# A change to a kernel

A Trainium2 kernel in Tile for eight cores. Each change is traced through the code before it is run; then its result is given, and at the end why.

## The inputs

From the reference program:

~~~python
D_MODEL = 1024
BATCH = 1
SEQ = 1024
DEPTH = 1
EPS = 1e-6
SC_WIDTH = 1024
SC_CONV_WIDTH = 3
SSM_D_INNER = 1024
SSM_HEADDIM = 64
SSM_HEADS = SSM_D_INNER // SSM_HEADDIM
SSM_GROUPS = 4
SSM_HPG = SSM_HEADS // SSM_GROUPS
SSM_STATE = 128
SSM_CONV_WIDTH = 4
SSM_CHUNK = 128
SSM_CONV_DIM = SSM_D_INNER + 2 * SSM_GROUPS * SSM_STATE
GLA_HEADS = 4
GLA_KEY_DIM = D_MODEL // 2
GLA_VAL_DIM = D_MODEL
GLA_HEAD_K = GLA_KEY_DIM // GLA_HEADS
GLA_HEAD_V = GLA_VAL_DIM // GLA_HEADS
GLA_GATE_RANK = 16
GLA_GATE_NORMALIZER = 16.0
GLA_CHUNK = 64
N_BRANCHES = 3
D_FF = 4 * D_MODEL
SPLIT_SIZES = (
    SC_WIDTH, SC_WIDTH, SC_WIDTH,
    SSM_D_INNER, SSM_CONV_DIM, SSM_HEADS,
    GLA_KEY_DIM, GLA_KEY_DIM, GLA_VAL_DIM, GLA_VAL_DIM, GLA_GATE_RANK,
    N_BRANCHES * D_MODEL,
)
IN_WIDTH = 12320
kernel_name = "hybrid_conv_ssd_gla_block"
_drawn_inputs = setup_float32
def setup_float32(seed: int = 0) -> dict:
    key = jax.random.key(0)
    ks = jax.random.split(key, 24)
    f32 = jnp.float32
    def nrm(k, shape, scale):
        return jax.random.normal(k, shape, f32) * scale
    dt0 = jnp.exp(jax.random.uniform(ks[7], (DEPTH, SSM_HEADS), f32, math.log(1e-3), math.log(1e-1)))
    return {
        "x": nrm(ks[0], (BATCH, SEQ, D_MODEL), 1.0),
        "norm_mix_w": 1.0 + nrm(ks[1], (DEPTH, D_MODEL), 0.02),
        "w_in": nrm(ks[2], (DEPTH, D_MODEL, IN_WIDTH), D_MODEL ** -0.5),
        "conv_a_w": nrm(ks[3], (DEPTH, SC_CONV_WIDTH, SC_WIDTH), SC_CONV_WIDTH ** -0.5),
        "w_out_a": nrm(ks[4], (DEPTH, SC_WIDTH, D_MODEL), SC_WIDTH ** -0.5),
        "ssm_conv_w": nrm(ks[5], (DEPTH, SSM_CONV_WIDTH, SSM_CONV_DIM), SSM_CONV_WIDTH ** -0.5),
        "ssm_conv_b": nrm(ks[6], (DEPTH, SSM_CONV_DIM), 0.02),
        "ssm_dt_bias": dt0 + jnp.log(-jnp.expm1(-dt0)),
        "ssm_a_log": jnp.log(jax.random.uniform(ks[8], (DEPTH, SSM_HEADS), f32, 1.0, 16.0)),
        "ssm_d": 1.0 + nrm(ks[9], (DEPTH, SSM_HEADS), 0.1),
        "ssm_norm_w": 1.0 + nrm(ks[10], (DEPTH, SSM_D_INNER), 0.02),
        "w_out_ssm": nrm(ks[11], (DEPTH, SSM_D_INNER, D_MODEL), SSM_D_INNER ** -0.5),
        "gla_w_gk2": nrm(ks[12], (DEPTH, GLA_GATE_RANK, GLA_KEY_DIM), GLA_GATE_RANK ** -0.5),
        "gla_b_gk": nrm(ks[13], (DEPTH, GLA_KEY_DIM), 0.1),
        "gla_norm_w": 1.0 + nrm(ks[14], (DEPTH, GLA_HEAD_V), 0.02),
        "w_out_gla": nrm(ks[15], (DEPTH, GLA_VAL_DIM, D_MODEL), GLA_VAL_DIM ** -0.5),
        "w_o": nrm(ks[16], (DEPTH, D_MODEL, D_MODEL), D_MODEL ** -0.5),
        "norm_mlp_w": 1.0 + nrm(ks[17], (DEPTH, D_MODEL), 0.02),
        "w_mlp_up": nrm(ks[18], (DEPTH, D_MODEL, D_FF), D_MODEL ** -0.5),
        "w_mlp_down": nrm(ks[19], (DEPTH, D_FF, D_MODEL), D_FF ** -0.5),
        "norm_f_w": 1.0 + nrm(ks[20], (D_MODEL,), 0.02),
    }
def setup_float32(seed=0):
    import zlib
    import numpy as np
    out = dict(_drawn_inputs(seed))
    spreads = {}
    factors = {'ssm_conv_b': 4.13,
     'ssm_norm_w': 6.615,
     'gla_b_gk': 4.717,
     'gla_norm_w': 8.0,
     'norm_mlp_w': 3.618,
     'norm_f_w': 2.96}
    for name, (base, spread) in spreads.items():
        noise = np.random.default_rng([zlib.crc32(name.encode()), seed]).standard_normal(out[name].shape)
        drawn = base * np.exp(spread * noise) if base else spread * noise
        out[name] = __import__('jax').numpy.asarray(drawn.astype(out[name].dtype))
    for name, factor in factors.items():
        out[name] = (out[name] * factor).astype(out[name].dtype)
    return out
def setup_inputs():
    return {k: jnp.asarray(v).astype(jnp.bfloat16) for k, v in setup_float32(0).items()}
~~~

## The kernel

This version passes the check below. Parts that the changes do not touch are left out, as marked.

~~~python
from concourse import mybir
import concourse.bass as bass
from concourse.masks import make_identity
from concourse.replica_groups import CoreAddress, get_dma_mask_from_physical, logical_to_physical_core_id
F32, BF = mybir.dt.float32, mybir.dt.bfloat16
AF = mybir.ActivationFunctionType
ALU = mybir.AluOpType
PE = mybir.EngineType.PE
SP = mybir.EngineType.SP
PL = mybir.EngineType.Pool
ALL8 = [list(range(8))]
MC = ("core_a", "core_b", "hbm")
G4 = ("core_b", "hbm")
EPS = 1e-6
OFF_Z, OFF_XS, OFF_B, OFF_C, OFF_DT = 3072, 4096, 5120, 5632, 6144
OFF_Q, OFF_K, OFF_V, OFF_G, OFF_GK, OFF_GATE = 6160, 6672, 7184, 8208, 9232, 9248
def input_shard_spec():
    return {
        "x": (None, MC, None),
        "conv_a_w": (None, None, MC),
        "ssm_dt_bias": (None, G4),
        "ssm_a_log": (None, G4),
        "ssm_d": (None, G4),
        "ssm_norm_w": (None, G4),
        "gla_w_gk2": (None, None, G4),
        "gla_b_gk": (None, G4),
    }
def kernel(tc, ins, outs):
    nc = tc.nc
    pid = nc.partition_id()
    w_in = ins["w_in"]
    mm = nc.tensor.matmul
    V, S, P = nc.vector, nc.scalar, nc.gpsimd
    def wcols(start, n):
        return w_in[0, :, bass.ds(start, n)].rearrange("(k p) c -> p k c", p=128)
    with (
        tc.manual_schedule(engines={PE, SP, PL}),
        tc.sbuf_pool(name="long", bufs=1) as L,
    ):
        slot = [L.tile([128, 8, 1024], BF, name="slot%d" % i) for i in range(7)]
        xs, hs = slot[4][:, 0, :], slot[4][:, 1, :].rearrange("p (k t) -> p k t", t=128)
        wA = slot[5][:, :, 0:384].rearrange("p k (b c) -> p k b c", c=128)
        nc.sync.dma_start(out=xs, in_=ins["x"][0, :, :])
        vp = L.tile([16, 128], BF, name="vp")
        nc.sync.dma_start(out=vp[0:8, :], in_=ins["norm_mix_w"][0, :].rearrange("(a b) -> a b", b=128))
        nc.sync.dma_start(out=vp[8:16, :], in_=ins["norm_mlp_w"][0, :].rearrange("(a b) -> a b", b=128))
        for b in range(3):
            nc.sync.dma_start(out=wA[:, :, b, :], in_=wcols(1024 * b + pid * 128, 128))
        neghalf = L.tile([128, 1], F32, name="neghalf")
        P.memset(neghalf[:], -0.5)
        warm = L.tile([128, 1], F32, name="warm")
        S.activation(warm[:], neghalf[:], AF.Exp)
        vc = L.tile([3, 128], BF, name="vc")
        nc.scalar.dma_start(out=vc[:], in_=ins["conv_a_w"][0, :, :])
        ident = L.tile([128, 128], BF, name="ident")
        make_identity(nc, ident[:])
        zero = slot[6][:, 0, 0:512]
        P.memset(zero, 0.0)
        negone = L.tile([128, 1], F32, name="negone")
        P.memset(negone[:], -1.0)
        hraw = L.tile([128, 8, 1024], BF, name="hT")
        hT = hraw[:].rearrange("p r (k t) -> p k r t", t=128)
        recvA = L.tile([128, 8, 128], BF, name="recvA")
        recvY = L.tile([128, 8, 2, 128], BF, name="recvY")
        sendY = L.tile([128, 8, 2, 128], BF, name="sendY")
        recvG = L.tile([128, 8, 5, 128], BF, name="recvG")
        VT = L.tile([128, 19], F32, name="VT")
        rk = L.tile([128, 8], F32, name="rk")
        ogA = nc.dram_tensor("ogA", [8, 128, 512], BF)
        ogB = nc.dram_tensor("ogB", [8, 128, 512], BF)
        ob = sendY[:].rearrange("p a b c -> p (a b c)")[:, 0:1024]
        def rstd_of(pool, ms, eps, tag, e=-0.5):
            r = pool.tile([128, 1], F32, name="rs_" + tag)
            P.tensor_scalar(r[:], ms, eps, None, ALU.add)
            P.tensor_tensor(r[:], r[:], (neghalf if e == -0.5 else negone)[:], ALU.pow)
            return r
        def follow(b, a, why):
            tc.add_manual_dep(b.ins, a.ins.name, mybir.DependencyInfo(mybir.DependencyClass.NoSync, mybir.DependencyReason.DATA), reason=why)
        def behind_head(d):
            tc.add_manual_dep(d.ins, headed[0].ins.name, mybir.DependencyInfo(mybir.DependencyClass.Sync, mybir.DependencyReason.DATA), reason="bulk loads behind the exchange")
        def load_rows(t, src, behind=None):
            v = src.rearrange("(k p) c -> p k c", p=128)
            for i in range(2):
                d = nc.sync.dma_start(out=t[:, 4 * i:4 * i + 4, :], in_=v[:, 4 * i:4 * i + 4, :])
                if behind is not None:
                    tc.add_manual_dep(d.ins, behind.ins.name, mybir.DependencyInfo(mybir.DependencyClass.Sync, mybir.DependencyReason.DATA), reason="bulk load behind the exchange")
            return t
        def upw(i):
            return ins["w_mlp_up"][0, :, 1024 * i:1024 * i + 1024]
        def gate(b, c, n):
            if b == 0 and c < 4:
                return recvG[:, c:c + n, 0, :]
            p0 = 16 + 8 * b + c
            return recvG[:].rearrange("p a b c -> p (a b) c")[:, p0:p0 + n, :]
        headed = []
        def body(a, cc):
            acc = hraw[:, 0:2, :].rearrange("p a b -> p (a b)").bitcast(F32).rearrange("p (a b) -> p a b", b=128)
            sA, sY, sG, sF, sR, sB = cc.sems[0:6]
            g = nc.s_assert_within(pid - 4 * a, 0, 3, skip_runtime_bounds_check_because="inside the arm of this half of the cores")
            ng = (1, 5)[a]
            with tc.sbuf_pool(name="s1", bufs=1) as A:
                sendA = A.tile([128, 8, 128], BF, name="sendA")
                sendG = A.tile([128, 8, ng, 128], BF, name="sendG")
                T = lambda n, shape, d=BF: (n, A.tile(shape, d, name=n))
                common = [
                    T("w0", [128, 8, 512]),
                    T("w1", [128, 8, 256]),
                    T("w3", [128, 8, 16]),
                    T("vs", [18, 128]),
                ]
                if a == 0:
                    C = dict(common + [
                        T("w2", [128, 8, 128]),
                        T("brow", [1, 512]),
                        T("hp", [128, 3, 4]),
# ... lines 116 to 124 left out
                else:
                    C = dict(common + [
# ... lines 127 to 141 left out
                    ])
                (ssm_loads, gla_loads)[a](nc, ins, g, wcols, C, behind_head)
                woA = load_rows(slot[0], ins["w_out_a"][0])
                woB = load_rows(slot[1], ins["w_out_ssm"][0])
                woC = load_rows(slot[2], ins["w_out_gla"][0])
                wo = load_rows(slot[3], ins["w_o"][0])
                up2 = load_rows(slot[6], upw(2))
                with (
                    tc.sbuf_pool(name="s1w", bufs=2) as W,
                    tc.psum_pool(name="ps0", bufs=2) as Q0,
                ):
                    UA = W.tile([128, 1026], BF, name="UA", bufs=1)
                    diagA = W.tile([128, 3, 128], BF, name="diagA", bufs=1)
                    V.memset(UA[:, 0:2], 0.0)
                    def stageAm(pa, j, q):
                        for b in range(3):
                            for k in range(4 * q, 4 * q + 4):
                                mm(pa[:, b, :], lhsT=wA[:, k, b, :], rhs=hT[:, k, j, :], start=(k == 0 and b == 0), stop=(k == 7 and b == 2))
                    def stageAe(pa, j):
                        ax = W.tile([128, 2, 128], BF, name="ax")
                        S.copy(ax[:], pa[:, 0:2, :])
                        V.tensor_tensor(UA[:, 2 + 128 * j:130 + 128 * j], pa[:, 2, :], ax[:, 0, :], ALU.mult)
                        return ax
                    def stageA2(j, ax):
                        pu = Q0.tile([128, 128], F32, name="pu", bufs=1)
                        for k in range(3):
                            mm(pu[:], lhsT=diagA[:, k, :], rhs=UA[:, 128 * j + k:128 * j + k + 128], start=(k == 0), stop=(k == 2))
                        C["sent"] = V.tensor_tensor(sendA[:, j, :], pu[:], ax[:, 1, :], ALU.mult)
                    early = (ssm_early, gla_early)[a](nc, C, hT, ident, Q0, follow)
                    pv = Q0.tile([128, 3], BF, name="pv", bufs=2)
                    nc.tensor.transpose(pv[:], vc[:], ident[0:3, 0:3])
                    V.tensor_copy(VT[:, 16:19], pv[:])
                    for k in range(3):
                        V.tensor_scalar(diagA[:, k, :], ident[:], VT[:, 16 + k:17 + k], None, ALU.mult)
                    pas = {}
                    for j in range(4):
                        pas[j] = Q0.tile([128, 3, 128], F32, name="pa", bufs=4)
                        stageAm(pas[j], j, 0)
                    prev = None
                    for j in range(8):
                        if j >= 4:
                            pas[j] = Q0.tile([128, 3, 128], F32, name="pa", bufs=4)
# ... lines 184 to 187 left out
                        if j in early:
                            early[j]()
                        if prev is not None:
                            stageA2(j - 1, prev)
                        prev = cur
# ... lines 193 to 197 left out
                def t_out(pool, psum, yn, j, nw):
                    po = psum.tile([128, 2, 128], BF, name="pto", bufs=1)
                    for t in range(2):
                        nc.tensor.transpose(po[:, t, :], yn[:, 128 * t:128 * t + 128], ident[:])
                    for t in range(2):
                        S.activation(sendY[:, j, t, :], po[:, t, :], AF.Copy, scale=nw[:, t:t + 1])
                incs = []
                def send_g():
                    incs.append(cc.remote_dma_broadcast_einops(recvG[:, :, 0:ng, :], sendG[:], remote_sem=sG, rearrange="R p S t f -> S p R t f"))
                pyA = []
                def proj_a(m0, psum, n):
                    for c in range(m0, m0 + n):
                        if c % 4 == 0:
                            pyA.append(psum.tile([128, 4, 128], F32, name="pbig", bufs=2))
                        for k in range(8):
                            mm(pyA[-1][:, c % 4, :], lhsT=woA[:, k, 128 * c:128 * c + 128], rhs=recvA[:, k, :], start=(k == 0), stop=(k == 7))
                def finish(last):
                    inc = cc.remote_dma_broadcast_einops(recvY[:], sendY[:], remote_sem=sY, rearrange="R p S t f -> S p R t f")
                    cc.wait_inc(sY, inc, acquire=[recvY[:]])
                    cc.wait_inc(sG, incs[0], acquire=[recvG[:]])
                    for h in range(2):
                        e = V.scalar_tensor_tensor(acc[:, 4 * h:4 * h + 4, :], gate(0, 4 * h, 4), 1.0, pyA[h][:], ALU.add, ALU.mult)
                        tc.add_manual_dep(e.ins, last.ins.name, mybir.DependencyInfo(mybir.DependencyClass.NoSync, mybir.DependencyReason.DATA), reason="merge behind the last chunk")
                (ssm_arm, gla_arm)[a](tc, nc, g, C, hT, ident, sendY, sendG, rstd_of, t_out, proj_a, send_g, finish)
# ... lines 222 to 224 left out
            ):
                slotb = R.tile([128, 8, 1024], BF, name="slotb")
                xown = R.tile([128, 1024], BF, name="xown")
                dx = nc.sync.dma_start(out=xown[:], in_=ins["x"][0, :, :])
                tc.add_manual_dep(dx.ins, sent.ins.name, mybir.DependencyInfo(mybir.DependencyClass.Sync, mybir.DependencyReason.DATA), reason="load behind the exchange")
                nfb = R.tile([128, 1024], BF, name="nfb")
                nc.sync.dma_start(out=nfb[:], in_=ins["norm_f_w"][:].unsqueeze(0).to_broadcast([128, 1024]))
                mT = R.tile([128, 8, 128], BF, name="mT")
                x1 = R.tile([128, 1024], F32, name="x1")
                with tc.psum_pool(name="psr", bufs=3, reuse_waits="tile") as QR, tc.sbuf_pool(name="roww", bufs=2, reuse_waits="tile") as RW:
                    up.append(up2)
                    up.append(load_rows(slot[0], upw(3), sent))
                    dnw = lambda i: ins["w_mlp_down"][0, 1024 * i:1024 * i + 1024, :]
                    dn = [load_rows(slotb, dnw(0), sent)]
                    for b, (w, rhs) in enumerate((
                        (woB, lambda k: recvY[:, k // 2, k % 2, :]),
                        (woC, lambda k: recvY[:, 4 + k // 2, k % 2, :]),
                    ), 1):
                        n = 4 // b
                        for h in range(2 * b):
                            py = QR.tile([128, n, 128], F32, name="py")
                            for m in range(n):
                                c = 128 * (n * h + m)
                                for k in range(8):
                                    mm(py[:, m, :], lhsT=w[:, k, c:c + 128], rhs=rhs(k), start=(k == 0), stop=(k == 7))
                            hs = slice(n * h, n * h + n)
                            tmp = RW.tile([128, n, 128], F32, name="tmp")
                            V.scalar_tensor_tensor(tmp[:], gate(b, n * h, n), 1.0, py[:], ALU.add, ALU.mult)
                            V.tensor_tensor((mT if b == 2 else acc)[:, hs, :], tmp[:], acc[:, hs, :], ALU.add)
                        dn.append(load_rows(slot[b], dnw(b), sent))
                    dn.append(load_rows(hraw, dnw(3), sent))
                    def hpiece(n):
                        pt2 = QR.tile([128, 2, 128], BF, name="pt2", bufs=2)
                        for t in range(2):
                            c = 256 * n + 128 * t
                            nc.tensor.transpose(pt2[:, t, :], x1b[:, c:c + 128], ident[:])
                        V.tensor_tensor(h2T[:, 2 * n:2 * n + 2, :], pt2[:], VT[:, 8 + 2 * n:10 + 2 * n].unsqueeze(2).to_broadcast([128, 2, 128]), ALU.mult)
                    aT = R.tile([128, 32, 128], BF, name="aT")
                    ss2 = R.tile([128, 4], F32, name="ss2")
                    x1b = R.tile([128, 1024], BF, name="x1b")
                    h2T = R.tile([128, 8, 128], BF, name="h2T")
                    def wo_mm(px, n, ks):
                        for k in ks:
                            mm(px, lhsT=mT[:, k, :], rhs=wo[:, k, 256 * n:256 * n + 256], start=(k == 0), stop=(k == 7))
                    def wo_out(px, n):
                        ns = slice(256 * n, 256 * n + 256)
                        V.scalar_tensor_tensor(x1[:, ns], px, 0.5, xown[:, ns], ALU.mult, ALU.add)
                        S.copy(x1b[:, ns], x1[:, ns])
                    px = [QR.tile([128, 512], F32, name="px", bufs=2)[:, 0:256] for n in range(2)]
# ... lines 274 to 278 left out
                    for n in (2, 3):
                        p = QR.tile([128, 512], F32, name="px", bufs=2)[:, 0:256]
# ... lines 281 to 286 left out
                    pu0 = QR.tile([128, 4, 128], F32, name="py")
                    def up0(ks):
                        for f in range(4):
                            for k in ks:
                                mm(pu0[:, f, :], lhsT=up[0][:, k, 128 * f:128 * f + 128], rhs=h2T[:, k, :], start=(k == 0 and f == 0), stop=(k == 7 and f == 3))
# ... lines 292 to 294 left out
                    rl = R.tile([128, 4, 128], BF, name="rl0")
                    S.activation(rl[:], pu0[:], AF.Relu)
                    V.tensor_tensor(aT[:, 0:4, :], rl[:], rl[:], ALU.mult)
                    for n in range(4):
                        ns = slice(256 * n, 256 * n + 256)
                        jk = RW.tile([128, 256], BF, name="jk", bufs=1)
                        S.activation(jk[:], x1[:, ns], AF.Square, scale=1.0 / 32, accum_out=ss2[:, n:n + 1])
                    sst = R.tile([128, 1], F32, name="sst")
                    V.reduce_sum(sst[:], ss2[:], mybir.AxisListType.X)
                    r1q = rstd_of(R, sst[:], EPS, "m", -1.0)
                    for f4 in range(1, 8):
                        pu = QR.tile([128, 4, 128], F32, name="py")
# ... lines 307 to 311 left out
                        rl = RW.tile([128, 4, 128], BF, name="rl", bufs=3)
                        S.activation(rl[:], pu[:], AF.Relu)
                        V.tensor_tensor(aT[:, 4 * f4:4 * f4 + 4, :], rl[:], rl[:], ALU.mult)
                    x2 = R.tile([128, 1024], F32, name="x2")
                    x2w = R.tile([128, 512], F32, name="x2w")
                    ss3 = R.tile([128, 4], F32, name="ss3")
                    P.memset(ss3[:, 3:4], EPS)
                    for i, (lo, n) in enumerate(((0, 512), (512, 384), (896, 128))):
                        ns = slice(lo, lo + n)
                        po = QR.tile([128, 512], F32, name="px", bufs=2)[:, 0:n]
                        for kt in range(32):
                            mm(po, lhsT=aT[:, kt, :], rhs=dn[kt // 8][:, kt % 8, ns], start=(kt == 0), stop=(kt == 31))
                        V.scalar_tensor_tensor(x2[:, ns], po, r1q[:], x1[:, ns], ALU.mult, ALU.add)
                        jk = RW.tile([128, 512], BF, name="jk2")
                        S.activation(jk[:, 0:n], x2[:, ns], AF.Square, scale=1.0 / 32, accum_out=ss3[:, i:i + 1])
                        if i == 0:
                            V.tensor_tensor(ob[:, 0:512], x2[:, ns], nfb[:, ns], ALU.mult)
                            to_rank0(cc, sF, lambda r: ogA[r], ob[:, 0:512], ogA[:])
                        else:
                            V.tensor_tensor(x2w[:, lo - 512:lo - 512 + n], x2[:, ns], nfb[:, ns], ALU.mult)
                    r3 = R.tile([128, 1], F32, name="r3")
                    V.reduce_sum(r3[:], ss3[:], mybir.AxisListType.X)
                    P.tensor_tensor(r3[:], r3[:], neghalf[:], ALU.pow)
                    V.tensor_scalar(ob[:, 512:832], x2w[:, 0:320], r3[:], None, ALU.mult)
                    S.activation(ob[:, 832:1024], x2w[:, 320:512], AF.Copy, scale=r3[:])
                    to_rank0(cc, sR, lambda r: rk[:, r:r + 1], r3[:], rk[:])
                    to_rank0(cc, sB, lambda r: ogB[r], ob[:, 512:1024], ogB[:])
                    if a == 0:
                        with tc.If(pid < 1):
                            sa = slot[4][:, :, 0:512]
                            ov = outs[0][0, :, :].rearrange("(r p) f -> p r f", p=128)
                            for q in range(2):
                                nc.sync.dma_start(out=sa[:, 4 * q:4 * q + 4, :], in_=ogA[4 * q:4 * q + 4].rearrange("r p f -> p r f"))
                            for q in range(4):
                                for r in (2 * q, 2 * q + 1):
                                    if r in (3, 6):
                                        S.activation(sa[:, r, :], sa[:, r, :], AF.Copy, scale=rk[:, r:r + 1])
                                    else:
                                        V.tensor_scalar(sa[:, r, :], sa[:, r, :], rk[:, r:r + 1], None, ALU.mult)
                                nc.sync.dma_start(out=ov[:, 2 * q:2 * q + 2, 0:512], in_=sa[:, 2 * q:2 * q + 2, :])
                            nc.sync.dma_start(out=outs[0][0, :, 512:1024].rearrange("(r p) f -> r p f", p=128), in_=ogB[:])
        def to_rank0(cc, sem, dst, src, whole):
            for arm in tc.SwitchCoreId([PL], n=128):
                root = arm.logical - arm.logical % 8
                phys = [logical_to_physical_core_id(root + r, 0) for r in range(8)]
                to = CoreAddress.from_physical(phys[0])
                masks = [get_dma_mask_from_physical(p, phys[0]) for p in phys]
                r = arm.logical % 8
                cc.remote_dma(dst(r), src, remote_sem=sem, pid=to.pnc, routing_id=to.rid, dma_engine_mask=masks[r])
                if r == 0:
                    cc.wait_inc(sem, sum(m.bit_count() for m in masks), acquire=[whole])
        with tc.collective(replica_groups=ALL8, shared_outs=[hraw[:], recvA[:], recvY[:], recvG[:], ogA[:], ogB[:], rk[:]], sems=8) as cc:
            with tc.sbuf_pool(name="front", bufs=1) as W, tc.psum_pool(name="psf", bufs=1) as Q:
                pz = Q.tile([128, 512], F32, name="pz")
                def busy(n):
                    for _ in range(n):
                        mm(pz[:], lhsT=zero[:, 0:128], rhs=zero, start=True, stop=True)
                busy(9)
                pv = Q.tile([128, 16], BF, name="pv")
                nc.tensor.transpose(pv[:], vp[:], ident[0:16, 0:16])
                V.tensor_copy(VT[:, 0:16], pv[:])
                junk = W.tile([128, 1024], BF, name="junk")
                ss = W.tile([128, 1], F32, name="ssx")
                S.activation(junk[:], xs, AF.Square, scale=1.0 / 32, accum_out=ss[:])
                r = rstd_of(W, ss[:], EPS, "x")
                dr = W.tile([128, 128], BF, name="dr")
                V.tensor_scalar(dr[:], ident[:], r[:], None, ALU.mult)
                pt = Q.tile([128, 8, 128], F32, name="pt")
                for k in range(8):
                    mm(pt[:, k, :], lhsT=xs[:, 128 * k:128 * k + 128], rhs=dr[:], start=True, stop=True)
                for q in range(2):
                    e = V.tensor_tensor(hs[:, 4 * q:4 * q + 4, :], pt[:, 4 * q:4 * q + 4, :], VT[:, 4 * q:4 * q + 4].unsqueeze(2).to_broadcast([128, 4, 128]), ALU.mult)
                    dst = hraw[:, :, 512 * q:512 * q + 512].rearrange("p r (k t) -> p r k t", t=128)
                    inc = cc.remote_dma_broadcast_einops(dst, hs[:, 4 * q:4 * q + 4, :], remote_sem=cc.sems[6 + q], repeat="R p k t -> S p R k t")
                    cc.wait_inc(cc.sems[6 + q], inc, acquire=[hraw[:, :, 512 * q:512 * q + 512]])
                busy(17)
                headed.append(e)
            with tc.If(pid < 4) as cmp:
                body(0, cc)
            with cmp.Else():
                body(1, cc)
def ssm_loads(nc, ins, g, wcols, C, behind_head):
    wd, wx, wz, wg, vs, brow, hp = C["w3"], C["w0"], C["w1"], C["w2"], C["vs"], C["brow"], C["hp"]
    ld = nc.sync.dma_start
    behind_head(ld(out=wd[:, :, 0:4], in_=wcols(g * 4 + OFF_DT, 4)))
    for i, n in enumerate(("ssm_dt_bias", "ssm_a_log", "ssm_d")):
        ld(out=hp[:, i, :], in_=ins[n][0:1, :].to_broadcast([128, 4]))
    ld(out=wx[:, :, 0:256], in_=wcols(g * 256 + OFF_XS, 256))
    ld(out=wx[:, :, 256:384], in_=wcols(g * 128 + OFF_B, 128))
    ld(out=wx[:, :, 384:512], in_=wcols(g * 128 + OFF_C, 128))
    cw, cb = ins["ssm_conv_w"], ins["ssm_conv_b"]
    for t, base in enumerate((g * 256, g * 256 + 128, g * 128 + 1024, g * 128 + 1536)):
        ld(out=vs[4 * t:4 * t + 4, :], in_=cw[0, :, bass.ds(base, 128)])
    ld(out=vs[16:18, :], in_=ins["ssm_norm_w"][0, :].rearrange("(a b) -> a b", b=128))
    ld(out=brow[:, 0:256], in_=cb[0:1, bass.ds(g * 256, 256)])
    ld(out=brow[:, 256:384], in_=cb[0:1, bass.ds(g * 128 + 1024, 128)])
    ld(out=brow[:, 384:512], in_=cb[0:1, bass.ds(g * 128 + 1536, 128)])
    ld(out=wz[:], in_=wcols(g * 256 + OFF_Z, 256))
    ld(out=wg[:, :, 0:128], in_=wcols(g * 128 + OFF_GATE, 128))
def gla_loads(nc, ins, h, wcols, C, behind_head):
    wk, wqk, wv, wg, gk2, vg_ = C["w3"], C["w1"], C["w0"], C["w2"], C["gk2"], C["vs"]
    ld = nc.sync.dma_start
    behind_head(ld(out=wk[:], in_=wcols(OFF_GK, 16)))
    ld(out=gk2[:], in_=ins["gla_w_gk2"][0, :, :])
    ld(out=vg_[0:1, :], in_=ins["gla_b_gk"][0:1, :])
    ld(out=vg_[1:3, :], in_=ins["gla_norm_w"][0, :].rearrange("(a b) -> a b", b=128))
    ld(out=wg[:], in_=wcols(h * 640 + (OFF_GATE + 512), 640))
    ld(out=wqk[:, :, 0:128], in_=wcols(h * 128 + OFF_Q, 128))
    ld(out=wqk[:, :, 128:256], in_=wcols(h * 128 + OFF_K, 128))
    ld(out=wv[:, :, 0:256], in_=wcols(h * 256 + OFF_V, 256))
    ld(out=wv[:, :, 256:512], in_=wcols(h * 256 + OFF_G, 256))
def ssm_early(nc, C, hT, ident, Q0, follow):
    mm = nc.tensor.matmul
    V, S, P = nc.vector, nc.scalar, nc.gpsimd
    C["follow"] = follow
    P.memset(C["triU"][:], 1.0)
    P.affine_select(out=C["triU"][:], in_=C["triU"][:], compare_op=ALU.is_ge, fill=0.0, base=0, pattern=[[1, 128]], channel_multiplier=-1)
# ... lines 429 to 431 left out
    P.affine_select(out=C["mneg"][:], in_=C["mneg"][:], compare_op=ALU.is_ge, fill=-1e30, base=0, pattern=[[1, 128]], channel_multiplier=-1)
    dv, dt, dta, Aexp, hp, wd = C["dv"], C["dt"], C["dta"], C["Aexp"], C["hp"], C["w3"]
    v84 = lambda t, n=8: t.rearrange("p (j h) -> p j h", h=4)
    bc = lambda t, n: t.unsqueeze(1).to_broadcast([128, n, 4])
    def half(c):
        pd = Q0.tile([128, 16], F32, name="pv", bufs=2)
        for i in range(4):
            j = 4 * c + i
            for k in range(8):
                mm(pd[:, 4 * i:4 * i + 4], lhsT=hT[:, k, j, :], rhs=wd[:, k, 0:4], start=(k == 0), stop=(k == 7))
        V.tensor_tensor(v84(dv[:, 16 * c:16 * c + 16]), v84(pd[:]), bc(hp[:, 0, :], 4), ALU.add)
    def fin():
        e = S.activation(dt[:], dv[:], AF.Softplus)
        follow(S.activation(Aexp[:], hp[:, 1, :], AF.Exp), e, "the exponential behind the ramp")
        C["ready"] = V.scalar_tensor_tensor(v84(dta[:]), v84(dt[:]), -1.0, bc(Aexp[:], 8), ALU.mult, ALU.mult)
    return {4: lambda: half(0), 5: lambda: half(1), 6: fin, 8: lambda: None}
def gla_early(nc, C, hT, ident, Q0, follow):
    mm = nc.tensor.matmul
    V, S, P = nc.vector, nc.scalar, nc.gpsimd
    gl, G, gm, es, VG = C["gl"], C["G"], C["gm"], C["es"], C["VG"]
    P.memset(C["mask"][:], 1.0)
    P.affine_select(out=C["mask"][:], in_=C["mask"][:], compare_op=ALU.is_ge, fill=0.0, base=0, pattern=[[1, 128]], channel_multiplier=-1)
    P.memset(C["rst"][:], 1.0)
    P.memset(C["rst"][:, :, 0:1], 0.0)
    def low(c):
        if c == 0:
            pv = Q0.tile([128, 3], BF, name="pv", bufs=2)
            nc.tensor.transpose(pv[:], C["vs"][0:3, :], ident[0:3, 0:3])
            V.tensor_copy(VG[:], pv[:])
            V.tensor_scalar(C["nw"][:], VG[:, 1:3], 0.5, None, ALU.mult)
            V.tensor_scalar(C["nb"][:], VG[:, 0:1], -1.0, None, ALU.mult)
        cs = slice(512 * c, 512 * c + 512)
        p = Q0.tile([16, 512], F32, name="pv", bufs=2)
        for k in range(8):
            mm(p[:].rearrange("p (a b) -> p a b", b=128), lhsT=C["w3"][:, k, :], rhs=hT[:, k, 4 * c:4 * c + 4, :], start=(k == 0), stop=(k == 7))
        V.tensor_copy(gl[:, cs], p[:])
    def soft(c):
        p = Q0.tile([128, 512], F32, name="pv", bufs=2)
        mm(p[:], lhsT=C["gk2"][:], rhs=gl[:, 512 * c:512 * c + 512], start=True, stop=True)
        C["soft"] = S.activation(C["sp%d" % c][:], p[:], AF.Softplus, scale=-1.0, bias=C["nb"][:])
    def chain(c):
        c4 = slice(4 * c, 4 * c + 4)
        sp = C["sp%d" % c]
        sc = V.tensor_tensor_scan(G[:].rearrange("p a b -> p (a b)"), C["rst"][:].rearrange("p a b -> p (a b)"), sp[:], 0.0, ALU.mult, ALU.add)
        follow(sc, C["sent"], "the scan behind the ramp")
        V.tensor_copy(gm[:, 0, c4], G[:, :, 127])
        V.tensor_tensor(gm[:, 1, c4], G[:, :, 127], G[:, :, 63], ALU.subtract)
        V.tensor_copy(gm[:, 2, c4], G[:, :, 63])
        D = sp[:].rearrange("p (a b) -> p a b", b=128)
        V.tensor_tensor(D, G[:], gm[:, 2, c4].unsqueeze(2).to_broadcast([128, 4, 128]), ALU.subtract)
        follow(S.activation(C["Ek"][:, c4, :], D, AF.Exp, scale=1.0 / 16), C["soft"], "one table at a time")
        S.activation(C["Eq"][:, c4, :], D, AF.Exp, scale=-1.0 / 16)
        follow(S.activation(es[:, :, c4], gm[:, :, c4], AF.Exp, scale=-1.0 / 16), C["soft"], "one table at a time")
    return {3: lambda: low(0), 4: lambda: low(1), 5: lambda: soft(0), 6: lambda: soft(1), 8: lambda: (chain(0), chain(1))}
def ssm_arm(tc, nc, g, C, hT, ident, sendY, sendG, rstd_of, t_out, proj_a, send_g, finish):
    mm = nc.tensor.matmul
    V, S, P = nc.vector, nc.scalar, nc.gpsimd
# ... lines 489 to 492 left out
    ):
        wd, wx, wz, wg = C["w3"], C["w0"], C["w1"], C["w2"]
        vs, brow, hp, onesb, mneg, triU, ones = C["vs"], C["brow"], C["hp"], C["onesb"], C["mneg"], C["triU"], C["ones"]
        sel = A.tile([96, 32], BF, name="sel")
        V.tensor_tensor(sel[:], ident[0:96, 0:32], ident[0:96, 32:64], ALU.add)
        V.tensor_tensor(sel[:], sel[:], ident[0:96, 64:96], ALU.add)
        U = A.tile([128, 4, 1027], BF, name="U")
        V.memset(U[:, :, 0:3], 0.0)
        dt, dta = C["dt"], C["dta"]
        st = {}
        Sst = A.tile([128, 256], F32, name="Sst")
        bs = lambda j: slice(128 * j, 128 * j + 128)
        hb = lambda t, j: t[:, 4 * j:4 * j + 4].unsqueeze(2).to_broadcast([128, 4, 64])
        v464 = lambda t: t.rearrange("p (h c) -> p h c", c=64)
        def proj(j):
            px = Q.tile([128, 4, 128], F32, name="pbig", bufs=2)
            for t in range(4):
                for k in range(8):
                    mm(px[:, t, :], lhsT=wx[:, k, bs(t)], rhs=hT[:, k, j, :], start=(k == 0), stop=(k == 7))
            S.copy(U[:, :, 3 + 128 * j:131 + 128 * j], px[:])
        def zproj(j):
            pz = Q.tile([128, 256], F32, name="pbig", bufs=2)
            for k in range(8):
                mm(pz[:], lhsT=hT[:, k, j, :], rhs=wz[:, k, :], start=(k == 0), stop=(k == 7))
            tz = W.tile([128, 256], BF, name="tz", bufs=1)
            S.activation(tz[:], pz[:], AF.Tanh, scale=0.5)
            sz = W.tile([128, 256], BF, name="sz", bufs=3)
            V.scalar_tensor_tensor(sz[:], tz[:], 1.0, pz[:], ALU.add, ALU.mult)
            st["sz", j] = sz
        def gproj(j):
            pg = Q.tile([128, 128], F32, name="pbig", bufs=2)
            for k in range(8):
                mm(pg[:], lhsT=wg[:, k, 0:128], rhs=hT[:, k, j, :], start=(k == 0), stop=(k == 7))
            S.activation(sendG[:, j, 0, :], pg[:], AF.Tanh, scale=0.5)
        def conv(j):
            p1 = Q.tile([128, 384], F32, name="pc1")
            mm(p1[:], lhsT=onesb[:], rhs=brow[:, 0:384], start=True, stop=False)
            for t in range(3):
                for k in range(4):
                    mm(p1[:, bs(t)], lhsT=U[:, t, 128 * j + k:128 * j + k + 128], rhs=dg[:, t, k, :], start=False, stop=(t == 2 and k == 3))
            p2 = Q.tile([128, 2, 128], F32, name="pc2")
            for t in range(2):
                mm(p2[:, t, :], lhsT=brow[:, 256 + 128 * t:384 + 128 * t], rhs=onesb[:], start=True, stop=False)
                for k in range(4):
                    mm(p2[:, t, :], lhsT=dg[:, 2 + t, k, :], rhs=U[:, 2 + t, 128 * j + k:128 * j + k + 128], start=False, stop=(k == 3))
            t2 = W.tile([128, 2, 128], BF, name="t2", bufs=1)
            S.activation(t2[:], p2[:], AF.Tanh)
            s2 = W.tile([128, 2, 128], BF, name="s2")
            V.scalar_tensor_tensor(s2[:], t2[:], 1.0, p2[:], ALU.add, ALU.mult)
            t1 = W.tile([128, 384], BF, name="t1", bufs=1)
            S.activation(t1[:], p1[:], AF.Tanh)
            s1 = W.tile([128, 384], BF, name="s1")
            V.scalar_tensor_tensor(s1[:], t1[:], 1.0, p1[:], ALU.add, ALU.mult)
            xdt = W.tile([128, 256], BF, name="xdt")
            V.tensor_tensor(v464(xdt[:]), v464(s1[:, 0:256]), hb(dt, j), ALU.mult)
            xde = W.tile([128, 256], BF, name="xde")
            P.tensor_tensor(v464(xde[:]), v464(xdt[:]), hb(de, j), ALU.mult)
            xD = W.tile([128, 256], BF, name="xD")
            P.tensor_tensor(v464(xD[:]), v464(s1[:, 0:256]), hp[:, 2, :].unsqueeze(2).to_broadcast([128, 4, 64]), ALU.mult)
            st["s1", j], st["s2", j], st["xdt", j], st["xde", j], st["xD", j] = s1, s2, xdt, xde, xD
        def seg(j):
            pg = Q.tile([128, 4, 128], F32, name="pseg")
            mm(pg[:], lhsT=ident[:], rhs=mneg[:].unsqueeze(1).to_broadcast([128, 4, 128]), start=True, stop=False)
            for h in range(4):
                mm(pg[:, h, :], lhsT=sel[:, 4 * j + h:4 * j + h + 1].to_broadcast([96, 128]), rhs=A3T[:], start=False, stop=(h == 3))
            E = W.tile([128, 4, 128], BF, name="E")
            for h in range(4):
                S.activation(E[:, h, :], pg[:, h, :], AF.Exp, bias=nac[:, 4 * j + h:4 * j + h + 1])
            st["E", j] = E
        def cbm(j):
            pc = Q.tile([128, 128], F32, name="pmisc")
            s2 = st["s2", j]
            mm(pc[:], lhsT=s2[:, 0, :], rhs=s2[:, 1, :], start=True, stop=True)
            M = W.tile([128, 4, 128], BF, name="M")
            V.tensor_tensor(M[:], st["E", j][:], pc[:].unsqueeze(1).to_broadcast([128, 4, 128]), ALU.mult)
            st["M", j] = M
        def ystage(j):
            s1, s2, M, xdt = st["s1", j], st["s2", j], st["M", j], st["xdt", j]
            py = Q.tile([128, 2, 256], F32, name="py")
            if j > 0:
                mm(py[:, 1, :], lhsT=s2[:, 1, :], rhs=st["Sb", j][:], start=True, stop=True)
            mm(py[:, 0, :], lhsT=ident[:], rhs=st["xD", j][:], start=True, stop=False)
            for h in range(4):
                mm(py[:, 0, 64 * h:64 * h + 64], lhsT=M[:, h, :], rhs=xdt[:, 64 * h:64 * h + 64], start=False, stop=(h == 3))
            if j < 7:
                ps = Q.tile([128, 256], F32, name="pmisc")
                mm(ps[:], lhsT=s1[:, 256:384], rhs=st["xde", j][:], start=True, stop=True)
                if j == 0:
                    V.tensor_copy(Sst[:], ps[:])
                else:
                    P.tensor_tensor(v464(Sst[:]), v464(Sst[:]), hb(cd, j), ALU.mult)
                    V.tensor_tensor(Sst[:], Sst[:], ps[:], ALU.add)
                Sb = W.tile([128, 256], BF, name="Sb")
                S.copy(Sb[:], Sst[:])
                st["Sb", j + 1] = Sb
            yz = W.tile([128, 256], F32, name="yz", bufs=1)
            if j > 0:
                V.tensor_tensor(v464(yz[:]), v464(py[:, 1, :]), hb(ea, j), ALU.mult)
                V.tensor_tensor(yz[:], yz[:], py[:, 0, :], ALU.add)
                V.tensor_tensor(yz[:], yz[:], st["sz", j][:], ALU.mult)
            else:
                V.tensor_tensor(yz[:], py[:, 0, :], st["sz", j][:], ALU.mult)
            jk = W.tile([128, 256], BF, name="jk")
            ss = W.tile([128, 1], F32, name="ss")
            S.activation(jk[:], yz[:], AF.Square, scale=1.0 / 16, accum_out=ss[:])
            r = rstd_of(W, ss[:], 4 * EPS, "y")
            yn = W.tile([128, 256], BF, name="yn", bufs=3)
            st["last"] = V.tensor_scalar(yn[:], yz[:], r[:], None, ALU.mult)
            st["yn", j] = yn
        pvs = Q.tile([128, 18], BF, name="pmisc")
        nc.tensor.transpose(pvs[:], vs[:], ident[0:18, 0:18])
        VS = A.tile([128, 18], F32, name="VS")
        V.tensor_copy(VS[:], pvs[:])
        proj(0)
        zproj(0)
        pac = Q.tile([128, 64], F32, name="pmisc")
        mm(pac[:, 0:32], lhsT=triU[:], rhs=dta[:], start=True, stop=True)
        mm(pac[:, 32:64], lhsT=ones[:], rhs=dta[:], start=True, stop=True)
        ac = A.tile([128, 64], F32, name="ac")
        V.tensor_copy(ac[:], pac[:])
        A3 = A.tile([128, 3, 32], BF, name="A3")
        r1 = A.tile([128, 32], F32, name="r1")
        V.tensor_copy(A3[:, 0, :], ac[:, 0:32])
        V.tensor_tensor(r1[:], ac[:, 0:32], A3[:, 0, :], ALU.subtract)
        V.tensor_copy(A3[:, 1, :], r1[:])
        V.tensor_tensor(A3[:, 2, :], r1[:], A3[:, 1, :], ALU.subtract)
        dg = A.tile([128, 4, 4, 128], BF, name="dg")
        for t in range(4):
            for k in range(4):
                c = 4 * t + k
                V.tensor_scalar(dg[:, t, k, :], ident[:], VS[:, c:c + 1], 0.5, ALU.mult, ALU.mult)
        C["follow"](V.tensor_scalar(brow[:], brow[:], 0.5, None, ALU.mult), C["ready"], "the bias behind the ramp")
        proj(1)
        pa3 = Q.tile([96, 128], BF, name="pmisc")
        nc.tensor.transpose(pa3[:], A3[:].rearrange("p a b -> p (a b)"), ident[:])
        A3T = A.tile([96, 128], BF, name="A3T")
        V.tensor_copy(A3T[:], pa3[:])
        nac = A.tile([128, 32], F32, name="nac")
        V.tensor_scalar(nac[:], ac[:, 0:32], -1.0, None, ALU.mult)
        ea = A.tile([128, 32], F32, name="ea")
        S.activation(ea[:], ac[:, 0:32], AF.Exp)
        cd = A.tile([128, 32], F32, name="cd")
        S.activation(cd[:], ac[:, 32:64], AF.Exp)
        de = A.tile([128, 32], F32, name="de")
        V.tensor_tensor(de[:], ac[:, 32:64], ac[:, 0:32], ALU.subtract)
        S.activation(de[:], de[:], AF.Exp)
        for j in range(8):
# ... lines 640 to 642 left out
            elif j == 6:
                gproj(0)
            else:
                gproj(1)
                gproj(2)
# ... lines 648 to 650 left out
            if j < 7:
                zproj(j + 1)
            else:
                gproj(3)
            cbm(j)
# ... lines 656 to 668 left out
def gla_arm(tc, nc, h, C, hT, ident, sendY, sendG, rstd_of, t_out, proj_a, send_g, finish):
    mm = nc.tensor.matmul
    V, S, P = nc.vector, nc.scalar, nc.gpsimd
# ... lines 672 to 675 left out
    ):
# ... lines 677 to 679 left out
        for i in range(2):
            t = A.tile([128, 128], BF, name="scb%d" % i)
# ... lines 682 to 685 left out
        Sst = A.tile([128, 256], F32, name="Sg")
        bs = lambda j: slice(128 * j, 128 * j + 128)
        def qk(j):
            p = Q.tile([128, 2, 128], F32, name="pqk")
            for t in range(2):
                for k in range(8):
                    mm(p[:, t, :], lhsT=wqk[:, k, bs(t)], rhs=hT[:, k, j, :], start=(k == 0), stop=(k == 7))
            kt = W.tile([128, 128], BF, name="kt")
            V.tensor_tensor(kt[:], p[:, 1, :], Ek[:, j, :], ALU.mult)
            qt = W.tile([128, 128], BF, name="qt")
            V.scalar_tensor_tensor(qt[:], p[:, 0, :], 128.0 ** -0.5, Eq[:, j, :], ALU.mult, ALU.mult)
            st["qt", j], st["kt", j] = qt, kt
        def vg(j, bank="pbig", bufs=2):
            p = Q.tile([128, 512], F32, name=bank, bufs=bufs)
            for k in range(8):
                mm(p[:], lhsT=hT[:, k, j, :], rhs=wv[:, k, :], start=(k == 0), stop=(k == 7))
            v = W.tile([128, 256], BF, name="v")
            S.copy(v[:], p[:, 0:256])
            tg = W.tile([128, 256], BF, name="tg")
            S.activation(tg[:], p[:, 256:512], AF.Tanh, scale=0.5)
            sg = W.tile([128, 256], BF, name="sg")
            V.scalar_tensor_tensor(sg[:], tg[:], 1.0, p[:, 256:512], ALU.add, ALU.mult)
            st["v", j], st["sg", j] = v, sg
        def gates(j, bank="pbig", bufs=2):
            p = Q.tile([128, 4, 128], F32, name=bank, bufs=bufs)
            for t in range(4):
                for k in range(8):
                    mm(p[:, t, :], lhsT=wg[:, k, bs(t)], rhs=hT[:, k, j, :], start=(k == 0), stop=(k == 7))
            S.activation(sendG[:, j, 0:4, :], p[:], AF.Tanh, scale=0.5)
        def gate5(c):
            p = Q.tile([128, 512], F32, name="pbig", bufs=2)
            for k in range(8):
                mm(p[:].rearrange("p (a b) -> p a b", b=128), lhsT=wg[:, k, 512:640], rhs=hT[:, k, 4 * c:4 * c + 4, :], start=(k == 0), stop=(k == 7))
            S.activation(sendG[:, 4 * c:4 * c + 4, 4, :], p[:].rearrange("p (a b) -> p a b", b=128), AF.Tanh, scale=0.5)
        def sc(j):
            qt, kt = st["qt", j], st["kt", j]
            pk = Q.tile([128, 128], BF, name="pmisc")
            nc.tensor.transpose(pk[:], kt[:], ident[:])
            kl = W.tile([128, 128], BF, name="kl")
            V.tensor_copy(kl[:], pk[:])
            st["kl", j] = kl
            p = Q.tile([128, 512], F32, name="psc")
            mm(p[:, 64:128], lhsT=kt[:], rhs=qt[:, 64:128], start=True, stop=True)
            mm(p[0:64, 0:64], lhsT=kt[:, 0:64], rhs=qt[:, 0:64], start=True, stop=True)
            s = scb[j % 2]
            V.tensor_tensor(s[:, 64:128], p[:, 64:128], mask[:, 64:128], ALU.mult)
            V.tensor_tensor(s[0:64, 0:64], p[0:64, 0:64], mask[0:64, 0:64], ALU.mult)
        def ostage(j):
            v = st["v", j]
            po = Q.tile([128, 512], F32, name="po")[:, 0:256]
            if j > 0:
                mm(po, lhsT=st["qt", j][:], rhs=st["Sq", j][:], start=True, stop=False)
            mm(po, lhsT=scb[j % 2][:], rhs=v[:], start=(j == 0), stop=True)
            if j < 7:
                pkv = Q.tile([128, 512], F32, name="pkv")[:, 0:256]
                mm(pkv, lhsT=st["kl", j][:], rhs=v[:], start=True, stop=True)
                if j == 0:
                    V.tensor_scalar(Sst[:], pkv, es[:, 1, j:j + 1], None, ALU.mult)
                else:
                    tmp = W.tile([128, 256], F32, name="tmpk", bufs=1)
                    S.activation(tmp[:], pkv, AF.Copy, scale=es[:, 1, j:j + 1])
                    V.scalar_tensor_tensor(Sst[:], Sst[:], es[:, 0, j:j + 1], tmp[:], ALU.mult, ALU.add)
                Sq = W.tile([128, 256], BF, name="Sq")
                V.tensor_scalar(Sq[:], Sst[:], es[:, 2, j + 1:j + 2], None, ALU.mult)
                st["Sq", j + 1] = Sq
            jk = W.tile([128, 256], BF, name="jkg", bufs=1)
            ss = W.tile([128, 1], F32, name="ssg")
            S.activation(jk[:], po, AF.Square, scale=1.0 / 16, accum_out=ss[:])
            r = rstd_of(W, ss[:], EPS, "o")
            yn = W.tile([128, 256], BF, name="yng", bufs=3)
# ... lines 756 to 760 left out
        for j in range(8):
# ... lines 762 to 770 left out
            if j < 7:
                vg(j + 1)
            else:
                send_g()
            if j > 0:
# ... lines 776 to 781 left out
~~~

## The check

Each version is built for the chip and then run in the instruction-level simulator with its race detector on. The run must end, and the outputs must be finite and agree with the reference within bounds. A version can fail by a data race, a semaphore race, a deadlock, NaN or inf, wrong values, a read of memory that it has not written, or a refusal by the build. The simulator fills memory that was never written with NaN and refuses most reads of bytes that still belong to an earlier tile. Tile gives a tile its slot at its first write; tiles of one tag take their slots in the order in which the code first writes them, while other ready work may be reordered; a deadlock over slots is found when the kernel is built.

## Change 1, to the kernel above

~~~diff
--- before.py
+++ after.py
@@ -42,8 +42,8 @@
         wA = slot[5][:, :, 0:384].rearrange("p k (b c) -> p k b c", c=128)
         nc.sync.dma_start(out=xs, in_=ins["x"][0, :, :])
         vp = L.tile([16, 128], BF, name="vp")
-        nc.sync.dma_start(out=vp[0:8, :], in_=ins["norm_mix_w"][0, :].rearrange("(a b) -> a b", b=128))
-        nc.sync.dma_start(out=vp[8:16, :], in_=ins["norm_mlp_w"][0, :].rearrange("(a b) -> a b", b=128))
+        nc.scalar.dma_start(out=vp[0:8, :], in_=ins["norm_mix_w"][0, :].rearrange("(a b) -> a b", b=128))
+        nc.scalar.dma_start(out=vp[8:16, :], in_=ins["norm_mlp_w"][0, :].rearrange("(a b) -> a b", b=128))
         for b in range(3):
             nc.sync.dma_start(out=wA[:, :, b, :], in_=wcols(1024 * b + pid * 128, 128))
         neghalf = L.tile([128, 1], F32, name="neghalf")
@@ -71,8 +71,7 @@
         ob = sendY[:].rearrange("p a b c -> p (a b c)")[:, 0:1024]
         def rstd_of(pool, ms, eps, tag, e=-0.5):
             r = pool.tile([128, 1], F32, name="rs_" + tag)
-            P.tensor_scalar(r[:], ms, eps, None, ALU.add)
-            P.tensor_tensor(r[:], r[:], (neghalf if e == -0.5 else negone)[:], ALU.pow)
+            P.scalar_tensor_tensor(r[:], ms, eps, (neghalf if e == -0.5 else negone)[:], ALU.add, ALU.pow)
             return r
         def follow(b, a, why):
             tc.add_manual_dep(b.ins, a.ins.name, mybir.DependencyInfo(mybir.DependencyClass.NoSync, mybir.DependencyReason.DATA), reason=why)
@@ -366,7 +365,7 @@
                 def busy(n):
                     for _ in range(n):
                         mm(pz[:], lhsT=zero[:, 0:128], rhs=zero, start=True, stop=True)
-                busy(9)
+                busy(6)
                 pv = Q.tile([128, 16], BF, name="pv")
                 nc.tensor.transpose(pv[:], vp[:], ident[0:16, 0:16])
                 V.tensor_copy(VT[:, 0:16], pv[:])
@@ -376,11 +375,11 @@
                 r = rstd_of(W, ss[:], EPS, "x")
                 dr = W.tile([128, 128], BF, name="dr")
                 V.tensor_scalar(dr[:], ident[:], r[:], None, ALU.mult)
-                pt = Q.tile([128, 8, 128], F32, name="pt")
+                pt = [Q.tile([128, 4, 128], F32, name="pt%d" % q) for q in range(2)]
                 for k in range(8):
-                    mm(pt[:, k, :], lhsT=xs[:, 128 * k:128 * k + 128], rhs=dr[:], start=True, stop=True)
+                    mm(pt[k // 4][:, k % 4, :], lhsT=xs[:, 128 * k:128 * k + 128], rhs=dr[:], start=True, stop=True)
                 for q in range(2):
-                    e = V.tensor_tensor(hs[:, 4 * q:4 * q + 4, :], pt[:, 4 * q:4 * q + 4, :], VT[:, 4 * q:4 * q + 4].unsqueeze(2).to_broadcast([128, 4, 128]), ALU.mult)
+                    e = V.tensor_tensor(hs[:, 4 * q:4 * q + 4, :], pt[q][:], VT[:, 4 * q:4 * q + 4].unsqueeze(2).to_broadcast([128, 4, 128]), ALU.mult)
                     dst = hraw[:, :, 512 * q:512 * q + 512].rearrange("p r (k t) -> p r k t", t=128)
                     inc = cc.remote_dma_broadcast_einops(dst, hs[:, 4 * q:4 * q + 4, :], remote_sem=cc.sems[6 + q], repeat="R p k t -> S p R k t")
                     cc.wait_inc(cc.sems[6 + q], inc, acquire=[hraw[:, :, 512 * q:512 * q + 512]])
@@ -580,7 +579,6 @@
                 if j == 0:
                     V.tensor_copy(Sst[:], ps[:])
                 else:
-                    P.tensor_tensor(v464(Sst[:]), v464(Sst[:]), hb(cd, j), ALU.mult)
                     V.tensor_tensor(Sst[:], Sst[:], ps[:], ALU.add)
                 Sb = W.tile([128, 256], BF, name="Sb")
                 S.copy(Sb[:], Sst[:])
@@ -596,6 +594,8 @@
             ss = W.tile([128, 1], F32, name="ss")
             S.activation(jk[:], yz[:], AF.Square, scale=1.0 / 16, accum_out=ss[:])
             r = rstd_of(W, ss[:], 4 * EPS, "y")
+            if j < 6:
+                P.tensor_tensor(v464(Sst[:]), v464(Sst[:]), hb(cd, j + 1), ALU.mult)
             yn = W.tile([128, 256], BF, name="yn", bufs=3)
             st["last"] = V.tensor_scalar(yn[:], yz[:], r[:], None, ALU.mult)
             st["yn", j] = yn
~~~

### Trace

1. The diff, in its order.
- Hunk 1: the two loads of `vp[0:8, :]` and `vp[8:16, :]` move from the sync queue to the scalar queue. Buffer `vp`, [16, 128] bf16.
- Hunk 2: `rstd_of` becomes one `P.scalar_tensor_tensor` with ops add and pow. It touches tiles `rs_x`, `rs_y`, `rs_o`, `rs_m` and reads `neghalf` or `negone`.
- Hunk 3: `busy(9)` becomes `busy(6)`. PSUM tile `pz`, matmul count only.
- Hunk 4: the PSUM tile `pt` [128, 8, 128] becomes two tiles, `pt0` and `pt1`, each [128, 4, 128] F32. The matmul destinations and the evacuation reads change.
- Hunks 5 and 6: in `ystage`, the Pool multiply of `Sst` by `hb(cd, j)` is removed from the head of the update and added behind `rstd_of`, guarded by `j < 6`, with `hb(cd, j + 1)`.

2. Hunk 1: who orders the two loads against the first read? The first reader is `nc.tensor.transpose(pv[:], vp[:], ident[0:16, 0:16])`. Both loads are traced before it and write the tile it names, so the tile tracker gives the transpose a wait on each completion. The scalar queue is a hardware descriptor queue, and these are plain bf16 to bf16 copies with no cast. The DMA page of the Trainium skill says the engine issuing a DMA does not matter to where it runs, and that only the full completion count means landed data. The wait is on completion, not on queue position, so moving queues loses nothing. Together the partitions 0..7 and 8..15 fill all 16 rows. ACT issues these loads with no wait on other engines' results, so they cannot hold up `warm`. Closed.

3. Hunk 2: are the values the same? The old pair gives r = ms + eps, then r = r pow e. The new form gives (in0 op0 scalar) op1 in1 = (ms + eps) pow e. The operand order matches the other use in the kernel, `V.scalar_tensor_tensor(x1[:, ns], px, 0.5, xown[:, ns], ALU.mult, ALU.add)`, which is px * 0.5 + xown. For `e=-1.0` (tag "m") the in1 is `negone`, so r1q = 1 / (ms + EPS), as before. For "y" eps is `4 * EPS`. The sum is positive in every call, so pow yields neither NaN nor inf.

4. Are those operands legal for Pool? The callers pass `ss[:]` or `sst[:]`, which are F32 SBUF tiles [128, 1] (`ssx`, `ss`, `ssg`, `sst`). None is in PSUM, which Pool cannot reach. `neghalf` and `negone` are SBUF F32 [128, 1] written by `P.memset` in the prologue. All start at partition 0, so the compiler's start-partition comparison for `scalar_tensor_tensor` is met. Add and pow each already run on Pool in the removed lines. Does Pool accept the combined instruction? The printed code has `scalar_tensor_tensor` only on the Vector engine, and the Trainium skill does not say whether Pool takes it. Nothing printed refuses it, so this stays an open residue, a possible build refusal.

5. Hazards of hunk 2 on Pool: the removed pair was a read-after-write of `r` on the same engine. The new form has one instruction writing `r` and no Pool-to-Pool dependency on it. Its input comes from the ACT accumulator output or a Vector reduction, a tracked cross-engine edge. `r[:]` is first written by this instruction, so the slot is taken here. `R` and `W` slots are taken as before: one allocation per call. Closed.

6. Hunk 3: `pz` is written by six matmuls in the first call and 17 in the second, each with start and stop true. Nothing reads `pz`. Its operand `zero` is set by the Pool memset, traced earlier. No semaphore count in the code depends on the number. Only timing changes.

7. Hunk 4, space: the pool `psf` has bufs=1. Before: `pz` 512 * 4 = 2048 bytes, `pv` padded to one bank, `pt` 8 * 128 * 4 = 4096 bytes, 4 banks in total. After: `pz` 1, `pv` 1, `pt0` 4 * 128 * 4 = 2048 bytes, `pt1` the same, 4 banks again out of 8. The explicit names give distinct tags, so bufs=1 does not make the second tile wait on the first.

8. Hunk 4, indices: k = 0 writes `pt[0][:, 0, :]`, k = 3 writes `pt[0][:, 3, :]`, k = 4 writes `pt[1][:, 0, :]`, k = 7 writes `pt[1][:, 3, :]`. Evacuation q = 0 reads blocks 0..3 and q = 1 reads blocks 4..7, the columns `hs[:, 4 * q:4 * q + 4, :]` expects. The shape [128, 4, 128] matches the broadcast `VT`. Does one matmul's `start=True` harm a neighbour in the bank? It clears status bits over the bank, not data, and no later matmul accumulates there, so blocks 0..2 keep their values. What of a bank conflict between Vector reading `pt0` and the PE writing `pt1`? They are in separate banks. Within each tile the Vector read waits for the four matmuls that wrote it. Vector also reads VT[:, 0:8], copied earlier from `pv`. Closed.

9. Hunk 4 leaves the broadcasts and waits unchanged: sems 6 and 7, one send and one `wait_inc` each, on `hraw` columns 0..511 and 512..1023. The last `e` still goes to `headed`. No semaphore increment changes.

10. Hunks 5 and 6, values by hand. Old: j = 0 sets S = ps0; j = 1 does S = S * cd1 + ps1; j = 6 does S = S * cd6 + ps6; j = 7 does nothing. New: j = 0 sets S = ps0, then at its end S = S * cd1. At j = 1 it adds ps1, then multiplies by cd2. At j = 3 it adds ps3, then multiplies by cd4. At j = 5 it adds ps5, then multiplies by cd6. At j = 6 it adds ps6 and the guard `j < 6` stops the multiply. At j = 7 `if j < 7` skips the update. The multiplies are cd1..cd6, once each, before the matching add, with the same F32 rounding.

11. Does the state sent to the next chunk get the multiply too early? `S.copy(Sb[:], Sst[:])` is traced inside the update, ahead of the multiply. In-place Pool write against that ACT read is a write-after-read on the tile `Sst`, which the tracker turns into a wait of Pool on ACT. So Sb for chunk j + 1 is S before decay, as before. The next `V.tensor_tensor(Sst[:], Sst[:], ps[:], ALU.add)` waits on the Pool write.

12. Index bound: `hb(cd, 6)` reads columns 24..27 of 32. `cd` is written by `S.activation(cd[:], ac[:, 32:64], AF.Exp)` before the loop over j; the calls of `ystage` fall in left-out lines, but the old j = 1 read needed `cd` as well. The new first read comes at the end of j = 0, which is also traced after the `cd` line if `ystage(0)` is called inside that loop.

13. Could Pool, whose order is held by `manual_schedule`, deadlock? The Pool order in `ystage(j)` is now: statistic r, then the multiply. The multiply needs the ACT copy and the Vector add of chunk j; the statistic needs the ACT Square. All are traced earlier than the multiply and none needs a later Pool instruction. The copy takes one of two `Sb` slots, released by matmuls of chunk j - 1, traced earlier still. The `yn` scaling needs r, which is in front of the multiply. Every edge points forward in code order. Closed.

14. Two Pool instructions on `Sst` never stand back to back with a cross-core read: each core keeps its own 16 partitions, and the Vector add lies between the multiplies. Closed.

15. Weighing. The split PSUM tiles and queue moves close on counts and tracked edges. The riskiest new access is the in-place Pool multiply of `Sst` behind the ACT read, closed by the tracked `S.copy(Sb[:], Sst[:])` and the guard `j < 6`. The remaining doubt is the build's acceptance of `scalar_tensor_tensor` on Pool, which no printed line denies. The forecast is a pass.

Verdict before the run: it passes the check (chance of passing: 84 in 100).

### Result

The version was refused by the build.

~~~text
ValueError: I-164: Engine Pool is invalid for TensorScalarPtr instruction. Must be DVE. A scalar_tensor_tensor runs only on the Vector engine (DVE), and the compiler refuses the program. Use nc.vector.scalar_tensor_tensor
~~~

## Trying a fix

The build refuses the program: I-164 says Engine Pool is invalid for a TensorScalarPtr instruction and must be DVE, because `scalar_tensor_tensor` runs only on the Vector engine. Change 1's line `P.scalar_tensor_tensor(...)` in `rstd_of` sets it off, since `P` is `nc.gpsimd`; trace step 4 left exactly this doubt open. The removed pair, a `tensor_scalar` and a `tensor_tensor`, was accepted on Pool. Every other printed `scalar_tensor_tensor` is on `V`, so this helper is the only place, and it serves tags x, y, o and m. A repair has to supply (ms + eps) pow e in an instruction form its engine accepts. Restoring the pair would undo the fusion; moving the one instruction to `V`, as the message advises, keeps it with the same operands.

~~~diff
--- before.py
+++ after.py
@@ -72,5 +72,5 @@
         def rstd_of(pool, ms, eps, tag, e=-0.5):
             r = pool.tile([128, 1], F32, name="rs_" + tag)
-            P.scalar_tensor_tensor(r[:], ms, eps, (neghalf if e == -0.5 else negone)[:], ALU.add, ALU.pow)
+            V.scalar_tensor_tensor(r[:], ms, eps, (neghalf if e == -0.5 else negone)[:], ALU.add, ALU.pow)
             return r
         def follow(b, a, why):
~~~

The form now stands on the engine that the message demands. Both tensor inputs are F32 SBUF columns starting at partition 0, and Tile tracks the waits on the statistic, the Pool memsets and the readers of `r`. Counts and space stay equal, and Pool's fixed order only loses an instruction. The new risk is `ALU.pow` on Vector, which no printed line uses, besides a fault in the other hunks that the refusal hid. Both seem small, so a pass is likely. Chance of passing: 87 in 100.

The patched version stopped with an error in the simulator.

~~~text
concourse.bass_interp.WorkerFailure: Worker process crashed during simulation: 1 (exit code 1), 2 (exit code 1), 3 (exit code 1), 4 (exit code 1), 5 (exit code 1), 6 (exit code 1), 7 (exit code 1), 8 (exit code 1)
Worker 1 raised NotImplementedError: DVE TensorScalarPtr wait:S[Activation_88]>=2 out=[dt.float32@rs_x_163_set:[[1, 128], [1, 1]]] in=[dt.float32@ssx_161_set:[[1, 128], [1, 1]], 0.000001, dt.float32@neghalf_120_set:[[1, 128], [1, 1]]] op0=AluOpType.add reverse0=False op1=AluOpType.pow reverse1=False apply_transpose=False is_tensor_scalar_addr=False is_scalar_tensor_tensor=True is_tensor_tensor_scan=False negate_second_output=False  update:S[DVE_88]++1 layer=timed_kernel: pow has no VectorE implementation on trn2 (neuron-cc rejects it); use GpSimd
(The other workers' errors are in this exception's `raised`, and on stderr.)
~~~

### A second try, on top of the first

The first fault is gone, as the build now accepts the engine, but the patch fell short: it carried `ALU.pow` onto Vector. Worker 1 raises NotImplementedError on a DVE TensorScalarPtr with output `rs_x_163_set`, inputs `ssx_161_set`, 0.000001 and `neghalf_120_set`, op0 add and op1 pow: pow has no VectorE implementation on trn2. It is the first `rstd_of`, tag x, in the front. So `scalar_tensor_tensor` must be on DVE and pow must be on GpSimd, and change 1's fused line cannot be met by either engine. A repair can supply ms + eps, then the power on Pool from a tensor exponent. The original pair does this in forms that the passing kernel ran; a fused `tensor_scalar` with pow is shown nowhere. That line alone is undone, and the other hunks stay.

~~~diff
--- before.py
+++ after.py
@@ -72,5 +72,6 @@
         def rstd_of(pool, ms, eps, tag, e=-0.5):
             r = pool.tile([128, 1], F32, name="rs_" + tag)
-            V.scalar_tensor_tensor(r[:], ms, eps, (neghalf if e == -0.5 else negone)[:], ALU.add, ALU.pow)
+            P.tensor_scalar(r[:], ms, eps, None, ALU.add)
+            P.tensor_tensor(r[:], r[:], (neghalf if e == -0.5 else negone)[:], ALU.pow)
             return r
         def follow(b, a, why):
~~~

Both instructions ran in the passing kernel with these operands, and `r3` uses the same Pool pow. The second reads on each partition what the same core wrote, so no new cross-core access arises. In `ystage` the pair stands before the moved `Sst` multiply, and neither needs anything later in Pool's order. Space and counts are as traced. What remains is a fault in the queue move, the split `pt` or the moved multiply that the two stops hid; steps 8, 10 and 11 hold against that. Chance of passing: 93 in 100.

The patched version passed the check.

The run confirms that the restored Pool pair is accepted and gives values within bounds; the patched version was not run on a chip. It cures the fault and gives up one part of the change, the single fused instruction in `rstd_of`. The queue move, `busy(6)`, the split `pt` and the moved `Sst` multiply pass together; no run tested any of them alone.

## Why change 1 failed

Two rules decide the case, and each comes from a message of a run. A `scalar_tensor_tensor` runs only on the Vector engine, and pow has no implementation there on trn2 and belongs on GpSimd. An instruction that joins the two has no engine left.

Before the change the helper kept them apart: `P.tensor_scalar` added eps, and `P.tensor_tensor` took the power with the exponent from `neghalf` or `negone`. Both forms are accepted on Pool.

On a chip. The build refuses this version, so no program exists and nothing reaches a chip.

The trace in hindsight. Step 4 reached the line and asked the right question, "Does Pool accept the combined instruction?", then gave way with "Nothing printed refuses it, so this stays an open residue". Step 15 turned that residue into support for a pass with "which no printed line denies". Add and pow each running on Pool does not make the fused form legal there; an instruction's legality on an engine does not follow from that of its operations.

The printed code gave a hint, not proof: every other `scalar_tensor_tensor` is issued from `V`, while both printed uses of `ALU.pow` in the kernel before the change are Pool `tensor_tensor` instructions. The first try followed only the first half of that hint.

The accounts of the four PSUM banks (step 7), the decay factors `cd1` to `cd6` (step 10) and the `vp` loads (step 2) recount correctly, and the passing run of the patched version is consistent with them.

To carry over. When a change fuses instructions into one or moves one to another engine, check that the engine takes both the instruction form and each of its operations; `scalar_tensor_tensor` must be issued from the Vector engine, and that engine has no pow on trn2, so an add and pow in that form has no engine to run on.
